# A change to a kernel

A Trainium2 kernel in raw Bass. Each change is traced through the code before it is run; then its result is given, and at the end why.

## The inputs

From the reference program:

~~~python
D_MODEL = 1024
BATCH = 1
SEQ = 256
DEPTH = 1
CHUNK = 64
D_PLE = 256
D_FF = 2816
D_CONV = 512
CONV_WIDTH = 31
N_HEADS_GLA = 4
D_GLA_K = 256
D_GLA_V = 512
HEAD_K = D_GLA_K // N_HEADS_GLA
HEAD_V = D_GLA_V // N_HEADS_GLA
GATE_RANK = 16
GATE_TAU = 16.0
D_MIX = D_CONV + D_GLA_V
D_IN = 2 * D_CONV + 2 * D_GLA_K + 2 * D_GLA_V + GATE_RANK
EPS = 1e-6
SPLIT_POINTS = (
    D_CONV,
    2 * D_CONV,
    2 * D_CONV + D_GLA_K,
    2 * D_CONV + 2 * D_GLA_K,
    2 * D_CONV + 2 * D_GLA_K + D_GLA_V,
    2 * D_CONV + 2 * D_GLA_K + 2 * D_GLA_V,
)
DEPTH_2 = 2
N_MIXERS = 2
N_A_LAYERS = (DEPTH_2 + 1) // 2
N_B_LAYERS = DEPTH_2 // 2
DA_HEADS = 8
DA_HEAD_DIM = 64
DA_V_DIM = 2 * DA_HEAD_DIM
Q_BLOCK = 128
REL_BUCKETS = 32
REL_MAX_EXACT = REL_BUCKETS // 2
REL_MAX_DIST = 128
SGU_CHUNK = 128
SGU_WIDTH = D_MODEL
SGU_GROUPS = 8
SGU_GROUP_DIM = SGU_WIDTH // SGU_GROUPS
N_MOD = 9
NEG_INF = -1e30
_drawn_inputs = setup_inputs
def setup_inputs(seed=0):
    out = dict(first_inputs(seed))
    for name, value in second_inputs(seed + 1).items():
        if name != "x":
            out[name + "_2"] = value
    return out
def setup_inputs(seed=0):
    import zlib
    import numpy as np
    out = dict(_drawn_inputs(seed))
    spreads = {}
    factors = {'conv_b': 3.447,
     'conv_ln_g': 2.671,
     'conv_ln_b': 7.12,
     'gate_b': 4.303,
     'gla_norm': 3.338,
     'ffn2_norm': 3.454,
     'ple_norm': 7.244,
     'ln_ffn1_2': 2.74,
     'ln_ffn2_2': 2.715,
     'attn_q_norm_2': 4.396,
     'attn_k_norm_2': 4.265,
     'attn_lq1_2': 64.0,
     'attn_lk1_2': 4.642,
     'attn_lq2_2': 48.104,
     'attn_subln_2': 12.989,
     'sgu_ln_g_2': 3.65,
     'sgu_ln_b_2': 25.606,
     'sgu_b_s_2': 2.712,
     'attn_lk2_2': 8.0}
    for name, (base, spread) in spreads.items():
        noise = np.random.default_rng([zlib.crc32(name.encode()), seed]).standard_normal(out[name].shape)
        drawn = base * np.exp(spread * noise) if base else spread * noise
        out[name] = __import__('jax').numpy.asarray(drawn.astype(out[name].dtype))
    for name, factor in factors.items():
        out[name] = (out[name] * factor).astype(out[name].dtype)
    return out
~~~

## The kernel

This version passes the check below. Parts that the changes do not touch are left out, as marked.

~~~python
from contextlib import ExitStack
import numpy as np
import concourse.bass as bass
from concourse import mybir
ALU = mybir.AluOpType
ACT = mybir.ActivationFunctionType
F32 = mybir.dt.float32
F32R = mybir.dt.float32r
I32 = mybir.dt.int32
AX_X = mybir.AxisListType.X
P = 128
T = 256
D = 1024
KT = D // P
F = 2816
NC = 256
STEPS = F // NC
# ... lines 18 to 20 left out
CONV = 31
# ... lines 22 to 24 left out
HA = 8
HEAD_SCALE = CHUNK ** -0.5
FILL = 2
LN_EXP = "natural_log_exp_and_others"
NB = 32
# ... lines 30 to 38 stand in the diff
assert sum(ROWS) == F // P and CH == 2 * D
STAGES = [("ffn", FFN_CHUNKS), ("mix", 14), ("ffn", FFN_CHUNKS), ("ple", 5), ("renorm", 0),
          ("ffn", FFN_CHUNKS), ("attn", 16), ("ffn", FFN_CHUNKS), ("renorm", 0),
          ("ffn", FFN_CHUNKS), ("sgu", 12), ("ffn", FFN_CHUNKS), ("renorm", 0)]
BASE = [sum(c for _, c in STAGES[:n]) for n in range(len(STAGES))]
TOTAL = sum(c for _, c in STAGES)
DEFER = (2, 7, 9, 11)
DEF_NO = [sum(m in DEFER for m in range(n)) for n in range(len(STAGES))]
# ... lines 47 to 51 left out
JOINT = [n > 0 and STAGES[n - 1][0] == "renorm" for n in range(len(STAGES))]
# ... lines 53 to 55 left out
AFTER_NO = [sum(AFTER_FFN[:n]) for n in range(len(STAGES))]
UP_NO = [sum(STEPS - (m in DEFER) for m in range(n) if STAGES[m][0] == "ffn") for n in range(len(STAGES))]
GATE_NO = [(STEPS - 1) * f for f in FFN_NO]
def rows_of(a):
    return KT if a < GATED else ROWS[(a - GATED) % 3]
def width(c):
    for n, (kind, count) in enumerate(STAGES):
# ... lines 63 to 80 stand in the diff
NCOLS = _at
X_PARTS = 4
SKEW = 384
def two_blocks(nc, a, out):
    with ExitStack() as ctx:
        def sb(name, shape, dt=F32):
            return ctx.enter_context(nc.sbuf_tensor(name, shape, dt))
        def sem(name):
            return ctx.enter_context(nc.semaphore(name))
# ... lines 90 to 93 left out
        xs = sb("xs", [P, 2, KT, T + 2], F32R)
        xs_hi, xs_lo = xs[:, 0, :, 0:T], xs[:, 1, :, 0:T]
# ... lines 96 to 103 stand in the diff
        cols = sb("cols_sb", [P, NCOLS])
        consts = sb("consts_sb", [P, 6, P])
        tri, low_mask, up_mask, ident, causal, pair_ones = (consts[:, i, :] for i in range(6))
        ones_d = sb("ones_d", [P, P])
        ones_c = sb("ones_c", [P, P])
        ones_v = sb("ones_v", [P, P])
        ones_1 = sb("ones_1", [P, P])
# ... lines 111 to 117 stand in the diff
        joint_g = sb("joint_g", [P, 2 * KT])
        joint_a = sb("joint_a", [P, 2 * KT])
# ... lines 120 to 150 left out
        q_s, k_s, log_a, e_pos, e_neg, k_exp = (carve(2 * T) for _ in range(6))
# ... lines 152 to 155 left out
        ln_mean_s, ln_rstd_s = carve(T), carve(T)
# ... lines 157 to 163 stand in the diff
        bias_t = carve(HA * SKEW).rearrange("p (h j) -> p h j", h=HA)
        top[0] = 0
        q_raw, k_raw, qk_sq, q_n, k_n = (carve(2 * T) for _ in range(5))
        va = carve(2 * T).rearrange("p (a n) -> p a n", a=2)
        logit = [carve(2 * SKEW).rearrange("p (c j) -> p c j", c=2) for _ in range(2)]
# ... lines 169 to 186 left out
        banks8 = ctx.enter_context(nc.psum_tensor("banks8", [P, 8, 2 * T], F32))
        bank = [banks8[:, i, :] for i in (0, 1, 2, 3, 4, 6, 5, 7)]
        GATE_UP_AT, DOWN_AT = (4, 6, 2), (6, 0, 4, 2)
# ... lines 190 to 194 left out
        raw_in = [sem(f"raw_in{i}") for i in range(SLOTS)]
        first_in = [sem(f"first_in{g}") for g in range(3)] + [raw_in[0]]
        first_hi, first_lo = sem("first_hi"), sem("first_lo")
        hi_ready, lo_ready, chunks_done = (sem(s) for s in ("hi_ready", "lo_ready", "chunks_done"))
        x_in = [sem(f"x_in{i}") for i in range(X_PARTS)]
        x_ready, sq_ready, ss_ready = sem("x_ready"), sem("sq_ready"), sem("ss_ready")
        log_ready, rstd_ready, t_ready = sem("log_ready"), sem("rstd_ready"), sem("t_ready")
        xhi_ready, xs_ready, sq_added = sem("xhi_ready"), sem("xs_ready"), sem("sq_added")
# ... lines 203 to 212 stand in the diff
        memsets, dve_chain = sem("memsets"), sem("dve_chain")
        out_done = sem("out_done")
        S = {}
        def ev(name):
            if name not in S:
                S[name] = sem(name)
            return S[name]
# ... lines 220 to 223 left out
        def modc(layer, m, k, n=1):
            return mod[:, layer, 8 * m + k:8 * m + k + n]
        def norm_cols(n):
# ... lines 227 to 231 left out
            layer, j = (0, n - 5) if n < 8 else (1, n - 9)
# ... lines 233 to 247 left out
        def sides(a):
            at = GATE_UP_AT[a % 3]
            return banks8[:, at:at + 2, 0:T], banks8[:, at:at + 2, T:2 * T]
        def two(t):
            return t[:, :].rearrange("p (a n) -> p a n", a=2)
# ... lines 253 to 261 stand in the diff
        OUT_BANK = [2, 4, 5, 0]
        @block.sync
        def _(sp):
            def load(c, src):
# ... lines 266 to 271 left out
                if c >= SLOTS:
                    sp.wait_ge(lo_ready, c - SLOTS + 1)
                sp.dma_start(raw[:, s, 0:width(c)].rearrange("p (k n) -> p k n", k=src.shape[1]), src)\
                    .then_inc(raw_in[s], 16)
            def over_k(w, at):
# ... lines 277 to 290 stand in the diff
                    w_in, w_down = a[f"ffn{f + 1}_w_in"][0], a[f"ffn{f + 1}_w_out"][0]
                    return w_in[:, 0:F], w_in[:, F:2 * F], w_down
                layer, j = (f - 2) // 2, f % 2 + 1
                return tuple(a[f"ffn{j}_{w}_2"][layer] for w in ("wg", "wu", "wd"))
            def ffn(n):
                gate, up, down = ffn_weights(n)
                f, c0 = FFN_NO[n], BASE[n]
                for i in range(FFN_CHUNKS):
                    if i < GATED:
                        load(c0 + i, over_k((gate, up)[i % 2], i // 2 * NC))
                    else:
                        pair, part = divmod(i - GATED, 3)
                        k0 = sum(ROWS[:part]) * P
                        w = down[k0:k0 + ROWS[part] * P, pair * NC:(pair + 1) * NC]
                        load(c0 + i, w.rearrange("(k p) n -> p k n", p=P))
# ... lines 306 to 320 stand in the diff
            sp.dma_start(cols[:, :], a["cols"]).then_inc(cols_in, 16)
            for n, (kind, _) in enumerate(STAGES):
# ... lines 323 to 325 left out
                elif kind == "mix":
                    for j, at in enumerate(MIX_COLS):
# ... lines 328 to 349 left out
            for k in range(0, KT, KT // X_PARTS):
                sp.wait_ge(x_ready, 8 * (len(STAGES) - 1) + k + KT // X_PARTS)
                sp.dma_start(out[:, k:k + KT // X_PARTS, :], x[:, k:k + KT // X_PARTS, :]).then_inc(out_done, 16)
            sp.wait_ge(out_done, 16 * X_PARTS)
        @block.gpsimd
        def _(pool):
            pool.memset(eps_col[:, :], EPS).then_inc(memsets, 1)
            pool.memset(one_col[:, :], 1.0).then_inc(memsets, 1)
            pool.memset(ones_d[:, :], 1.0 / D).then_inc(memsets, 1)
# ... lines 359 to 361 left out
            pool.memset(zero_col[:, :], 0.0).then_inc(memsets, 1)
# ... lines 363 to 384 left out
            pool.wait_ge(x_ready, 8 * 2)
# ... lines 386 to 389 left out
            for lo, n, at in ((SKEW - T, T, 0), (0, P, P)):
                src = bass.AP(skewed.tensor, P - 1 + at, [[SKEW - 1, P], [P * SKEW, HA], [1, n]])
# ... lines 392 to 400 left out
        def _(act):
# ... lines 402 to 424 left out
            def u_high(n, d, k):
                scale, shift = norm_cols(d)
# ... lines 427 to 439 left out
            def norm(n):
# ... lines 441 to 443 left out
                if not JOINT[n]:
# ... lines 445 to 474 left out
                    act.activation(rstd[:, 0:T], rstd[:, 0:T], ACT.Exp, scale=-0.5).then_inc(rstd_ready, 1)
# ... lines 476 to 478 left out
                for k in range(KT):
# ... lines 480 to 488 left out
                    if shift is None:
                        act.activation(xs_hi[:, k, :], xn[:, k, :], ACT.Copy).then_inc(xhi_ready, 1)
                    else:
                        act.activation(xs_hi[:, k, :], xn[:, k, :], ACT.Identity, bias=shift(k)).then_inc(xhi_ready, 1)
                if JOINT[n]:
                    act.wait_ge(ss_ready, n + 1)
                    total = bank[1][:, 0:T]
                    act.activation(rstd[:, T:2 * T], total, ACT.Ln, bias=eps_col[:, :]).then_inc(log_ready, 1)
                    act.wait_ge(log_ready, n + 1)
                    act.activation(rstd[:, T:2 * T], rstd[:, T:2 * T], ACT.Exp, scale=-0.5).then_inc(rstd_ready, 1)
            def ffn(n):
                f, c0 = FFN_NO[n], BASE[n]
                s0 = STEPS * f
# ... lines 502 to 504 left out
                def gate_low(s):
                    act.wait_ge(chunks_done, c0 + 2 * s + 1)
                    act.wait_ge(gu_ready, s0 + s)
                    act.activation(two(silu_g), sides(2 * s)[1], ACT.Copy).then_inc(gate_copied, 1)
                def silu_of_sum(s):
                    act.wait_ge(gate_summed, GATE_NO[n] + s)
                    act.activation(silu_g[:, :], silu_g[:, :], ACT.Silu).then_inc(silu_done, 1)
                def up_low(s):
                    act.wait_ge(chunks_done, c0 + 2 * s + 2)
                    if s0 + s:
                        act.wait_ge(gulo_ready, s0 + s)
                    act.activation(two(gu), sides(2 * s + 1)[1], ACT.Copy).then_inc(up_copied, 1)
# ... lines 517 to 543 stand in the diff
                        half = silu_g[:, j * T:(j + 1) * T]
                        bias = zero_col[:, :] if norm_cols(n)[1] is None else u_bias[:, 0, j, :]
                        ins = act.activation(half, half, ACT.Silu, bias=bias)
                    ins.then_inc(silu_done, 1)
                else:
                    split(c0 + 2)
# ... lines 550 to 556 stand in the diff
                        act.activation(lam_e[:, :], bank[1][:, SKEW:SKEW + 2], ACT.Exp).then_inc(ev("lam_exp"), 1)
                        at = COLS["final_norm"][0]
                        act.activation(joint_g[:, :], cols[:, at:at + 2 * KT], ACT.Square).then_inc(ev("joint_sq"), 1)
                        act.wait_ge(ev("joint_sq"), 1)
                        act.activation(joint_g[:, :], joint_g[:, :], ACT.Sqrt, bias=eps_col[:, :])\
# ... lines 562 to 564 left out
                for a in range(2, GATED + 1):
                    if a % 2:
                        gate_low(a // 2)
                    elif a > 2 or not d:
                        up_low(a // 2 - 1)
                    split(c0 + a + 2)
                    if a % 2:
# ... lines 572 to 578 stand in the diff
                    if a == GATED + 1 and f == 1:
                        act.wait_ge(ev("p_in"), 16)
# ... lines 581 to 587 stand in the diff
                split(c + 3)
                for pair, s in ((0, c + 4), (1, c + 6)):
                    act.wait_ge(chunks_done, c + 2 * pair + 1)
                    if pair:
                        act.wait_ge(ev("glu_done"), 1)
                    act.activation(silu_g[:, :], bank[1 + 2 * pair][:, :], ACT.Sigmoid).then_inc(ev("conv_sig"), 1)
# ... lines 594 to 598 left out
                act.activation(q_s, bank[4][:, :], ACT.Copy, scale=HEAD_SCALE).then_inc(ev("qk_copied"), 1)
                split(c + 7)
                act.wait_ge(chunks_done, c + 6)
                act.activation(k_s, bank[5][:, :], ACT.Copy).then_inc(ev("qk_copied"), 1)
                act.wait_ge(ev("glr_done"), 1)
                act.wait_ge(ev("glr_ones"), 1)
                act.activation(glr[0:16, :], bank[MISC][0:16, 0:T], ACT.Copy).then_inc(ev("glr_copied"), 1)
# ... lines 606 to 613 left out
                act.activation(e_neg, e_pos, ACT.Exp, scale=-1.0).then_inc(ev("la_act"), 1)
                act.wait_ge(ev("la_act"), 2)
                act.activation(e_pos, e_neg, ACT.Ln, bias=one_col[:, :]).then_inc(ev("la_act"), 1)
# ... lines 617 to 622 left out
                act.activation(e_neg, bank[MISC][:, :], ACT.Exp, scale=-1.0).then_inc(ev("e_done"), 1)
                split(c + 10)
                act.wait_ge(ev("cum_end"), 1)
                for i in range(8):
                    act.activation(k_exp[:, i * CHUNK:(i + 1) * CHUNK], bank[MISC][:, i * CHUNK:(i + 1) * CHUNK],
                                   ACT.Exp, scale=-1.0, bias=cum_end[:, i:i + 1]).then_inc(ev("k_exp"), 1)
                act.activation(decay, cum_end, ACT.Exp).then_inc(ev("decay"), 1)
                for m in range(2):
                    act.wait_ge(chunks_done, c + 9 + m)
                    act.activation(silu_r[:, 2 * m:2 * m + 2, :], bank[2 + m][:, :].rearrange("p (a n) -> p a n", a=2),
                                   ACT.Silu).then_inc(ev("silu_r"), 1)
# ... lines 634 to 642 left out
                for par, r in enumerate(o_rstd):
                    act.wait_ge(ev("o_ms"), par + 1)
                    act.activation(r, bank[4 + par][:, :], ACT.Ln, bias=eps_col[:, :]).then_inc(ev("o_log"), 1)
                    act.wait_ge(ev("o_log"), par + 1)
                    act.activation(r, r, ACT.Exp, scale=-0.5).then_inc(ev("o_rstd"), 1)
                for h in range(HG):
                    act.wait_ge(cs_t, h + 1)
                    act.activation(cs_hi[:, 4 + h, :], xn[:, 4 + h, :], ACT.Copy).then_inc(cs_hi_ready, 1)
# ... lines 651 to 656 left out
                for k in range(CT):
                    act.wait_ge(ev("ln_t"), k + 1)
                    act.activation(xn[:, k, :], conv_y[:, k, :], ACT.Silu, scale=col("conv_ln_g", k),
                                   bias=col("conv_ln_b", k)).then_inc(ev("ln_silu"), 1)
# ... lines 661 to 680 left out
            def attention(n):
                c = BASE[n]
                def heads(i, j):
                    e = 2 * i + j
                    for m in range(4):
                        comp, part = m % 2, m // 2
                        act.wait_ge(ev("peak"), 2 * e + part + 1)
                        seg = logit[j][:, comp, (P if part else 0):(SKEW if part else P)]
                        act.activation(seg, seg, ACT.Exp, bias=peak[j][:, m:m + 1],
                                       accum_out=total[j][:, m:m + 1]).then_inc(ev("exp"), 1)
                def turned(i, j):
                    act.wait_ge(ev("turned"), 2 * i + j + 1)
                    act.activation(attn_t, bank[MISC][:, 0:SKEW], ACT.Copy).then_inc(ev("turned_copied"), 1)
# ... lines 694 to 780 left out
            def gating(n):
# ... lines 782 to 790 left out
                for j in range(4):
# ... lines 792 to 794 left out
                    if j == 0:
                        for t in range(2):
                            act.wait_ge(ev("v_centred"), 2)
                            act.activation(xn[:, 0:4, :] if t == 0 else xn[:, 4:8, :],
                                           v_g[:, t, :].rearrange("p (a n) -> p a n", a=4), ACT.Square,
                                           accum_out=v_var[:, t:t + 1]).then_inc(ev("v_sq"), 1)
                        act.wait_ge(ev("v_sq"), 2)
                        act.activation(v_rt, v_var, ACT.Sqrt, scale=1.0 / D, bias=eps_col[:, :]).then_inc(ev("v_rt"), 1)
# ... lines 803 to 805 left out
                for k in range(KT):
                    act.wait_ge(cs_t, 12 + k + 1)
                    act.activation(cs_hi[:, k, :], xn[:, k, :], ACT.Copy).then_inc(cs_hi_ready, 1)
# ... lines 809 to 817 left out
        def _(dve):
# ... lines 819 to 839 left out
            def u_low(m, k):
                scale, shift = norm_cols(m)
# ... lines 842 to 854 left out
            def renormed(n, root):
                scale, _ = norm_cols(n)
                for k in range(KT):
                    dve.scalar_tensor_tensor(out=x[:, k, :], in0=x[:, k, :], scalar=scale(k), in1=root,
                                             op0=ALU.mult, op1=ALU.mult).then_inc(x_ready, 1)
            def norm(n):
                scale, shift = norm_cols(n)
                if n == 0:
                    dve.wait_ge(cols_in, 16)
                    first_low(0)
# ... lines 865 to 870 stand in the diff
                if STAGES[n][0] == "renorm":
# ... lines 872 to 889 left out
            def ffn(n):
                f, c0 = FFN_NO[n], BASE[n]
                s0 = STEPS * f
                d = n in DEFER
                def gate_sum(s):
                    dve.wait_ge(gate_copied, GATE_NO[n] + s)
                    dve.tensor_tensor(two(silu_g), sides(2 * s)[0], two(silu_g), ALU.add).then_inc(gate_summed, 1)
                def gu_mul(s):
                    done = UP_NO[n] + s + 1 - d
                    dve.wait_ge(up_copied, done)
                    dve.tensor_tensor(two(gu), sides(2 * s + 1)[0], two(gu), ALU.add).then_inc(up_summed, 1)
                    dve.wait_ge(up_summed, done)
                    dve.wait_ge(silu_done, s0 + s + 1)
                    dve.tensor_tensor(gu[:, :], gu[:, :], silu_g[:, :], ALU.mult).then_inc(gu_ready, 1)
# ... lines 904 to 923 stand in the diff
                        (lambda k: half_g[:, layer, 8 * (j // 2) + k:8 * (j // 2) + k + 1])
                    layer, j = (0, n - 5) if n < 8 else (1, n - 9)
                    for side in range(2):
                        for k in ks:
                            if side:
                                dve.wait_ge(side_added, KT * f + k + 1)
                            elif k == KT - 1:
                                dve.wait_ge(chunks_done, c0 + FFN_CHUNKS)
                            elif k == KT - 2:
                                dve.wait_ge(tile_done, f + 1)
                            else:
                                dve.wait_ge(chunks_done, c0 + GATED + 3 * (k // 2) + 3)
                            src = banks8[:, DOWN_AT[k // 2] + k % 2, side * T:(side + 1) * T]
                            dve.scalar_tensor_tensor(out=x[:, k, :], in0=src, scalar=factor(k), in1=x[:, k, :],
                                                     op0=ALU.mult, op1=ALU.add)\
                                .then_inc(x_ready if side else side_added, 1)
# ... lines 940 to 942 left out
                def early(pair):
# ... lines 944 to 947 left out
                    if plain:
                        dve.wait_ge(ev("plain_sq"), 8 * (nxt // 8) + 2 * pair + 2)
# ... lines 950 to 962 left out
                if d:
                    dve.wait_ge(gulo_ready, s0)
                    u_scale(n, 1, gu)
                    split(c0 + 3)
                    dve.wait_ge(silu_done, s0 + 1)
                    dve.wait_ge(u_scaled, 2 * DEF_NO[n] + 2)
                    for j in range(2):
                        half = slice(j * T, (j + 1) * T)
                        bias = zero_col[:, :] if norm_cols(n)[1] is None else u_bias[:, 1, j, :]
# ... lines 972 to 974 left out
                else:
# ... lines 976 to 979 left out
                    if JOINT[n]:
                        dve.wait_ge(t_ready, 8 * SPLIT_NO[n] + 8)
                        dve.wait_ge(rstd_ready, n + 1)
                        renormed(n - 1, rstd[:, T:2 * T])
# ... lines 984 to 996 stand in the diff
                        split(c0 + a + 2)
                        ada_part(steps)
                        gu_low(a // 2 - 1)
                    elif a <= GATED:
                        gate_sum(a // 2)
                        split(c0 + a + 2)
                        ada_part(steps)
                    else:
                        pair, part = divmod(a - GATED, 3)
# ... lines 1006 to 1038 left out
                link(dve.tensor_scalar(sub_g[:, :], col("attn_subln_2"), 1.0 - LAMBDA_INIT, None, ALU.mult))
# ... lines 1040 to 1044 left out
            def residual(n, done, banks=range(4), ks=range(KT), adds=True):
                kind = STAGES[n][0]
                layer, j = (0, n - 5) if n < 8 else (1, n - 9)
                for k in ks:
                    if k % 2 == 0:
                        dve.wait_ge(*done(k // 2))
                    src = bank[banks[k // 2]][:, (k % 2) * T:(k % 2 + 1) * T]
# ... lines 1052 to 1057 left out
                    dve.scalar_tensor_tensor(out=x[:, k, :], in0=src, scalar=factor, in1=x[:, k, :],
                                             op0=ALU.mult, op1=ALU.add).then_inc(x_ready, 1)
                    if adds and k % 2 == 0 and k > 1:
                        add_squares(n + 1, k // 2 - 1)
            def projected(n, c):
                done = lambda b: (chunks_done, c + b + 1)
# ... lines 1064 to 1072 left out
                residual(n, done, ks=range(6, KT), adds=False)
                u_low(d, 6)
                u_low(d, 7)
# ... lines 1076 to 1082 stand in the diff
                    at = COLS[g][0] + 8 * layer
                    link(dve.scalar_tensor_tensor(out=a_col[:, layer, 8 * j:8 * j + 8],
                                                  in0=modc(layer, 3 * j + 1, 0, 8), scalar=one_col[:, :],
                                                  in1=cols[:, at:at + 8], op0=ALU.add, op1=ALU.mult))
                if part == 0:
                    at = COLS["final_norm"][0] + 8 * layer
                    link(dve.tensor_tensor(joint_a[:, 8 * layer:8 * layer + 8], a_col[:, layer, 0:8], cols[:, at:at + 8],
                                           ALU.mult))
                link(dve.tensor_scalar(half_g[:, layer, 8 * part:8 * part + 8], modc(layer, 6 * part + 2, 0, 8),
                                       0.5, None, ALU.mult))
            conv_step = [0]
            def conv(count):
                for _ in range(count):
# ... lines 1096 to 1098 left out
                    pair, j, k = i // (2 * CONV), (i % (2 * CONV)) // 2, i % 2
                    k += 2 * pair
                    src = glu[:, k, j:j + T]
                    w = col("conv_w", k * CONV + j)
                    if j == 0:
                        dve.wait_ge(ev("glu_done"), pair + 1)
# ... lines 1105 to 1111 left out
            def mix(n):
# ... lines 1113 to 1115 left out
                def gated(pair):
                    dve.wait_ge(ev("glu_pad"), 1)
                    dve.wait_ge(ev("conv_sig"), pair + 1)
                    dve.wait_ge(chunks_done, c + 2 * pair + 2)
# ... lines 1120 to 1222 left out
            def attention(n):
                c = BASE[n]
                def scored(i, j):
# ... lines 1226 to 1228 left out
                    for comp in range(2):
                        dve.wait_ge(ev("logits"), e + 1)
                        src = bank[(0 if e == 7 else 4) + comp]
# ... lines 1232 to 1368 left out
        def _(pe):
# ... lines 1370 to 1456 left out
            def norm(n, after=False, within=False):
# ... lines 1458 to 1466 left out
                if AFTER_FFN[n] and d is None:
                    pe.wait_ge(x_ready, 8 * (n - 1) + 4)
                def plain(ks):
                    for k in ks:
# ... lines 1471 to 1473 left out
                            pe.wait_ge(ev("plain_sq"), 8 * (n // 8) + k + 1)
# ... lines 1475 to 1483 stand in the diff
                        pe.wait_ge(sq_added, 3 * PAIRED_NO[n] + k // 2 + 1)
# ... lines 1485 to 1487 left out
                                    skip_group_check=True)
# ... lines 1489 to 1495 stand in the diff
            def ffn(n):
                f, c0 = FFN_NO[n], BASE[n]
# ... lines 1498 to 1521 stand in the diff
                    wide_u(slot(0), GATE_UP_AT[0], n, True).then_inc(chunks_done, 1)
                    norm(n - JOINT[n], within=True)
# ... lines 1524 to 1527 left out
                else:
# ... lines 1529 to 1531 left out
                    if n == 0:
# ... lines 1533 to 1535 left out
                                  skip_group_check=True).then_inc(ev("lam_sum"), 1)
                        pe.wait_ge(ev("table_in"), 32)
# ... lines 1538 to 1544 stand in the diff
                    elif a >= 3:
                        pe.wait_ge(silu_done, s0 + a // 2)
                    wide_joined(slot(a), GATE_UP_AT[a % 3], n, False)
                if JOINT[n]:
                    pe.wait_ge(log_ready, n + 1)
# ... lines 1550 to 1558 stand in the diff
                    order = [(r, nb) for nb in range(2) for r in range(rows)] if last else \
                        [(r, nb) for r in range(rows) for nb in range(2)]
                    for r, nb in order:
                        k = k0 + r
                        if pair == 0 and nb == 0 and (k % 2 == 0):
                            pe.wait_ge(gulo_ready, s0 + k // 2 + 1)
                        ins = joined(banks8[:, DOWN_AT[pair] + nb, :], slot(a), r, nb, g_pair[:, :, k, :], k == 0,
# ... lines 1566 to 1700 left out
            def attention(n):
# ... lines 1702 to 1717 left out
                def turn(i, j):
                    e = 2 * i + j
                    pe.wait_ge(ev("attn"), 2 * e + 2)
                    if e:
                        pe.wait_ge(ev("turned_copied"), e)
                    if j == 0 and i in (1, 2):
                        pe.wait_ge(ev("sub_kept"), i)
                    for m in range(3):
                        ins = pe.matmul(bank[MISC][:, m * P:(m + 1) * P], attn[:, m * P:(m + 1) * P], ident,
                                        is_transpose=True, start=(m == 0), stop=True, skip_group_check=True)
                    ins.then_inc(ev("turned"), 1)
# ... lines 1729 to 1904 left out
def kernel(**inputs):
    import concourse.bacc as bacc
    from concourse.bass_utils import run_bass_kernel_spmd
    a = {k: np.asarray(v) for k, v in inputs.items()}
    def tiles(v):
# ... lines 1910 to 1915 stand in the diff
    consts, one_hot = shape_constants()
    arrays = {
        "x": a["x"][0].reshape(T, KT, P).transpose(2, 1, 0),
        "p": a["p"][0, 0].reshape(T, 2, P).transpose(2, 1, 0),
        "cols": np.concatenate([tiles(parts[k]) for k in COLS], 1),
        "lam": np.stack([a[k][0] for k in ("attn_lq1_2", "attn_lk1_2", "attn_lq2_2", "attn_lk2_2")], 1),
# ... lines 1922 to 1938 left out
~~~

## The check

Each version is built for the chip and then run in the instruction-level simulator with its race detector on. The run must end, and the outputs must be finite and agree with the reference within bounds. A version can fail by a data race, a semaphore race, a deadlock, NaN or inf, wrong values, a read of memory that it has not written, or a refusal by the build. The simulator fills memory that was never written with NaN and refuses most reads of bytes that still belong to an earlier tile.

## Change 1, to the kernel above

~~~diff
--- before.py
+++ after.py
@@ -30,9 +30,11 @@
 LAMBDA_INIT = 0.2
 FLT_MAX = float(np.finfo(np.float32).max)
 TINY = 1e-36
-ADA_W = 512
-ADA_FFN = 9 * D // ADA_W // 2
-ADA_PER = KT - 1
+QUADS = 4
+ADA_W = 9 * D // 2 // QUADS
+ADA_T = D // (P // QUADS)
+ADA_RING = 3
+ADA_TILES = ADA_W // P
 GATED = 2 * STEPS
 ROWS = (6, 8, 8)
 FFN_CHUNKS = GATED + 4 * len(ROWS)
@@ -63,18 +65,17 @@
         if kind == "ffn" and BASE[n] <= c < BASE[n] + count:
             return rows_of(c - BASE[n]) * NC
     return CH
-ADA_STEPS = {a: 3 if a % 2 else 2 if a in (8, 14, 20) else 1 for a in range(3, GATED)}
-ADA_STEPS.update({23: 4, 24: 3, 26: 4, 27: 3, 29: 4, 30: 3})
-_slots = [a for a in sorted(ADA_STEPS) for _ in range(ADA_STEPS[a])]
-assert len(_slots) == ADA_PER * ADA_FFN
-ADA_FROM, ADA_HALF, ADA_TO = ([_slots[ADA_PER * b + k] for b in range(ADA_FFN)] for k in (0, 2, ADA_PER - 1))
-ADA_BLOCKS = 2 * ADA_FFN
+ADA_STEPS = {a: 1 for a in range(3, GATED)}
+ADA_STEPS.update({23: 2, 24: 2, 26: 2, 27: 2, 29: 2, 30: 2, 32: 1})
+ADA_SLOT = [a for a in sorted(ADA_STEPS) for _ in range(ADA_STEPS[a])]
+assert len(ADA_SLOT) == ADA_T
+MOD_AT = {1: 0, 5: 1, 6: 2, 10: 3}
 COLS = {}
 _at = 0
 for _name, _n in [("ffn1_norm", 8), ("mix_norm", 8), ("ffn2_norm", 8), ("ple_norm", 8), ("final_norm", 8),
                   ("ln_out_2", 16), ("ln_ffn1_2", 16), ("ln_mix_2", 16), ("ln_ffn2_2", 16),
                   ("conv_b", 4), ("conv_ln_g", 4), ("conv_ln_b", 4), ("gla_norm", 4), ("conv_w", 4 * CONV),
-                  ("attn_q_norm_2", 1), ("attn_k_norm_2", 1), ("attn_subln_2", 1), ("c_2", 8),
+                  ("attn_q_norm_2", 1), ("attn_k_norm_2", 1), ("attn_subln_2", 1), ("c_2", ADA_T),
                   ("ada_b_2", 144)]:
     COLS[_name] = (_at, _n)
     _at += _n
@@ -96,8 +97,8 @@
         u_bias = sb("u_bias", [P, 2, 2, 1])
         xn = sb("xn", [P, KT, T])
         ub = sb("ub", [P, KT, T])
-        ada = sb("ada", [P, 2, 4 * ADA_W])
-        ada_acc = [sb(f"ada_acc{i}", [P, ADA_W]) for i in range(2)]
+        ada_flat = sb("ada", [P, 4 * D])
+        ada_acc = sb("ada_acc", [P, ADA_W])
         silu_g = sb("silu_g", [P, 2 * T])
         gu = sb("gu", [P, 2 * T])
         rstd = sb("rstd", [P, 2 * T])
@@ -111,7 +112,7 @@
         eps_col = sb("eps_col", [P, 1])
         one_col = sb("one_col", [P, 1])
         zero_col = sb("zero_col", [P, 1])
-        c_act = sb("c_act", [P, KT])
+        c_act = sb("c_act", [P, ADA_T])
         mod = sb("mod", [P, 2, 72])
         a_col = sb("a_col", [P, 2, 3 * KT])
         half_g = sb("half_g", [P, 2, 2 * KT])
@@ -157,7 +158,6 @@
         cum_end = carve(8)
         decay = carve(8)
         assert top[0] <= KEPT
-        ada_flat = ada[:, :, :].rearrange("p a n -> p (a n)")
         q_dec, k_neg, q_neg, k_pos, k_end = (ada_flat[:, i * 2 * T:(i + 1) * 2 * T] for i in range(5))
         silu_r = ada_flat[:, 10 * T:14 * T].rearrange("p (c t) -> p c t", c=4)
         top[0] = KEPT
@@ -203,10 +203,10 @@
         u_read, u_scaled = sem("u_read"), sem("u_scaled")
         silu_done, gu_ready, guhi_ready, gulo_ready = (sem(s) for s in ("silu_done", "gu_ready", "guhi_ready", "gulo_ready"))
         tile_done, side_added = sem("tile_done"), sem("side_added")
-        ada_in = [sem("ada_in0"), sem("ada_in1")]
+        ada_in = [sem(f"ada_in{i}") for i in range(ADA_RING)]
         gate_copied, gate_summed, up_copied, up_summed = \
             (sem(s) for s in ("gate_copied", "gate_summed", "up_copied", "up_summed"))
-        ada_first, ada_step, ada_summed, ada_stored = (sem(s) for s in ("ada_first", "ada_step", "ada_summed", "ada_stored"))
+        ada_step, ada_summed, ada_stored = (sem(s) for s in ("ada_step", "ada_summed", "ada_stored"))
         sq_folded, plain_added = sem("sq_folded"), sem("plain_added")
         cs_t, cs_hi_ready, cs_ready = sem("cs_t"), sem("cs_hi_ready"), sem("cs_ready")
         cols_in, consts_in = sem("cols_in"), sem("consts_in")
@@ -253,9 +253,8 @@
         def stat_banks(n):
             m = n + 1 if n + 1 < len(STAGES) and JOINT[n + 1] else n
             return (0, 1) if STAGES[m][0] == "ffn" else (STAT, MISC)
-        def turn_bank(b):
-            at = ADA_TO[b] + 2
-            return banks8[:, 1 if at < GATED + len(ROWS) else 2 if at < FFN_CHUNKS - len(ROWS) else 6, :]
+        def ada_slot(i):
+            return ada_flat[:, i % ADA_RING * ADA_W:(i % ADA_RING + 1) * ADA_W]
         MIX_COLS = [512, 0, 768, 256, 1024, 1280, 1536, 1792, 2048, 2304]
         SUB_BANK = [6, 6, 3, 3]
         Q_AT, K_AT, V_AT = [0, 2, 5, 8], [1, 4, 7, 10], [3, 6, 9, 11]
@@ -277,14 +276,14 @@
                 return w[:, at:at + NC].rearrange("(k p) n -> p k n", p=P)
             def over_f(w, at):
                 return w[at:at + NC, :].rearrange("(j p) n -> p j n", p=P)
-            def load_ada(f, b, half):
-                done = b + ADA_FFN * f
-                if done:
-                    sp.wait_ge(ada_step, ADA_PER * (done - 1) + (ADA_PER if half else 3))
-                at = (b + f % 2 * ADA_FFN) * ADA_W
-                src = a["ada_w_2"][f // 2, half * 512:(half + 1) * 512, at:at + ADA_W]
-                sp.dma_start(ada[:, half, :].rearrange("p (k n) -> p k n", k=4),
-                             src.rearrange("(k p) n -> p k n", p=P)).then_inc(ada_in[half], 16)
+            def load_ada(f, i):
+                step = ADA_T * f + i
+                if step >= ADA_RING:
+                    sp.wait_ge(ada_step, step - ADA_RING + 1)
+                w = a["ada_w_2"][f // 2, i * P // QUADS:(i + 1) * P // QUADS, f % 2 * QUADS * ADA_W:(f % 2 + 1) * QUADS * ADA_W]
+                for q in range(QUADS):
+                    sp.dma_start(ada_slot(step)[q * P // QUADS:(q + 1) * P // QUADS, :], w[:, q * ADA_W:(q + 1) * ADA_W])\
+                        .then_inc(ada_in[step % ADA_RING], 16)
             def ffn_weights(n):
                 f = FFN_NO[n]
                 if f < 2:
@@ -306,15 +305,13 @@
                     if f >= 4:
                         continue
                     if i == 4:
-                        if f:
-                            sp.wait_ge(x_ready, 8 * (n - JOINT[n]))
-                        load_ada(f, 0, 0)
-                        load_ada(f, 0, 1)
-                    for b in range(1, ADA_FFN):
-                        if ADA_HALF[b - 1] == i - 5:
-                            load_ada(f, b, 0)
-                        if ADA_TO[b - 1] == i - 5:
-                            load_ada(f, b, 1)
+                        if f == 1:
+                            sp.wait_ge(x_ready, 8 * n)
+                        for step in range(ADA_RING):
+                            load_ada(f, step)
+                    for step in range(ADA_RING, ADA_T):
+                        if ADA_SLOT[step - ADA_RING] == i - 5:
+                            load_ada(f, step)
             for i in range(X_PARTS):
                 k = slice(i * KT // X_PARTS, (i + 1) * KT // X_PARTS)
                 sp.dma_start(x[:, k, :], a["x"][:, k, :]).then_inc(x_in[i], 16)
@@ -517,27 +514,6 @@
                 def gu_high(s):
                     act.wait_ge(gu_ready, s0 + s + 1)
                     act.activation(g_pair[:, 0, 2 * s:2 * s + 2, :], two(gu), ACT.Copy).then_inc(guhi_ready, 1)
-                def ada_product(b):
-                    done = b + ADA_FFN * f
-                    act.wait_ge(ada_in[0], 16 * (done + 1))
-                    act.wait_ge(ev("c_act"), 1)
-                    if done > 1:
-                        act.wait_ge(ada_summed, done - 1)
-                    act.activation(ada_acc[done % 2][:, :], ada[:, 0, 0:ADA_W], ACT.Identity, scale=c_act[:, 0:1],
-                                   bias=zero_col[:, :]).then_inc(ada_first, 1)
-                def ada_store(b):
-                    done, at = b + ADA_FFN * f, 4 * (b + f % 2 * ADA_FFN)
-                    act.wait_ge(ada_summed, done + 1)
-                    for j in range(4):
-                        part = turn_bank(b)[:, j * P:(j + 1) * P]
-                        ins = act.activation(part, part, ACT.Copy, accum_out=mod[:, f // 2, at + j:at + j + 1])
-                    ins.then_inc(ada_stored, 1)
-                def ada_work(a):
-                    for b in range(ADA_FFN) if f < 4 else ():
-                        if ADA_TO[b] + 2 == a:
-                            ada_store(b)
-                        if ADA_FROM[b] == a:
-                            ada_product(b)
                 if d:
                     act.wait_ge(u_scaled, 2 * DEF_NO[n] + 1)
                     for j in range(2):
@@ -550,7 +526,7 @@
                     act.wait_ge(chunks_done, c0 + 1)
                     act.activation(two(silu_g), sides(0)[0], ACT.Silu).then_inc(silu_done, 1)
                     if n == 0:
-                        act.activation(c_act[:, :], cols[:, COLS["c_2"][0]:COLS["c_2"][0] + KT], ACT.Silu)\
+                        act.activation(c_act[:, :], cols[:, COLS["c_2"][0]:COLS["c_2"][0] + ADA_T], ACT.Silu)\
                             .then_inc(ev("c_act"), 1)
                         act.wait_ge(ev("lam_sum"), 1)
                         act.wait_ge(ev("rows_copied"), 1)
@@ -572,7 +548,6 @@
                         silu_of_sum(a // 2)
                     else:
                         gu_high(a // 2 - 1)
-                    ada_work(a)
                 act.preload_act_table_set(LN_EXP)
                 for a in range(GATED + 1, FFN_CHUNKS):
                     split(c0 + a + 2)
@@ -581,7 +556,6 @@
                         act.activation(p_hi[:, :, :], ub[:, 0:2, :], ACT.Copy).then_inc(ev("p_hi"), 1)
                     if (a - GATED) % 3 == 1 and a > GATED + 3:
                         early(n + 1, (a - GATED) // 3 - 1)
-                    ada_work(a)
             def mix(n):
                 c = BASE[n]
                 split(c + 2)
@@ -865,6 +839,8 @@
                     first_low(1)
                 if n + 1 < len(STAGES) and JOINT[n + 1]:
                     return
+                if n in MOD_AT:
+                    modulation(MOD_AT[n] // 2, MOD_AT[n] % 2)
                 if n in DEFER:
                     split(BASE[n] + 2)
                 dve.wait_ge(rstd_ready, n + 1 - JOINT[n])
@@ -904,20 +880,23 @@
                 def gu_low(s):
                     dve.wait_ge(guhi_ready, s0 + s + 1)
                     low(g_pair[:, 1, 2 * s:2 * s + 2, :], two(gu), g_pair[:, 0, 2 * s:2 * s + 2, :]).then_inc(gulo_ready, 1)
-                ada_at = [ADA_FFN * f * ADA_PER]
+                ada_at = [ADA_T * f]
                 def ada_part(count):
                     for _ in range(count if f < 4 else 0):
-                        done, k = ada_at[0] // ADA_PER, ada_at[0] % ADA_PER + 1
-                        if k == 1:
-                            dve.wait_ge(ada_first, done + 1)
+                        step = ada_at[0]
+                        i = step - ADA_T * f
+                        w, by = ada_slot(step), c_act[:, i:i + 1]
+                        dve.wait_ge(ada_in[step % ADA_RING], 16 * QUADS * (step // ADA_RING + 1))
+                        if i:
+                            dve.wait_ge(ada_step, step)
+                            ins = dve.scalar_tensor_tensor(out=ada_acc[:, :], in0=w, scalar=by, in1=ada_acc[:, :],
+                                                           op0=ALU.mult, op1=ALU.add)
                         else:
-                            dve.wait_ge(ada_step, ada_at[0])
-                        if k == 4:
-                            dve.wait_ge(ada_in[1], 16 * (done + 1))
-                        acc = ada_acc[done % 2][:, :]
-                        dve.scalar_tensor_tensor(out=acc, in0=ada[:, k // 4, k % 4 * ADA_W:(k % 4 + 1) * ADA_W],
-                                                 scalar=c_act[:, k:k + 1], in1=acc, op0=ALU.mult, op1=ALU.add)\
-                            .then_inc(ada_step, 1)
+                            dve.wait_ge(ev("c_act"), 1)
+                            if f:
+                                dve.wait_ge(ada_summed, f)
+                            ins = dve.tensor_scalar(ada_acc[:, :], w, by, None, ALU.mult)
+                        ins.then_inc(ada_step, 1)
                         ada_at[0] += 1
                 def two_sided(ks):
                     factor = (lambda k: 0.5) if n < 5 else \
@@ -984,13 +963,12 @@
                 for a in range(2, FFN_CHUNKS):
                     steps = ADA_STEPS.get(a, 0)
                     if a == FFN_CHUNKS - 1:
-                        if f < 4:
-                            modulation(f // 2, f % 2)
                         early(2)
                         fold(xn, sq_added, 3 * PAIRED_NO[nxt], sq_folded, 2 * AFTER_NO[nxt])
                         if plain:
                             fold(ub, plain_added, 0, ev("plain_folded"), 0)
                         split(c0 + a + 2)
+                        ada_part(steps)
                     elif a <= GATED and a % 2 == 0:
                         if a > 2 or not d:
                             gu_mul(a // 2 - 1)
@@ -1076,7 +1054,14 @@
                 add_squares(n + 1, 2)
                 split(c + 5)
             def modulation(layer, part):
-                dve.wait_ge(ada_stored, ADA_FFN * (2 * layer + part + 1))
+                f = 2 * layer + part
+                dve.wait_ge(ada_summed, f + 1)
+                made = mod[:, layer, 36 * part:36 * part + 36].rearrange("p (q b) -> p b q", q=QUADS)
+                for j, b in enumerate((4, 5, 6)):
+                    n0, n1 = 4 * j, min(4 * j + 4, ADA_TILES)
+                    turned = banks8[:, b, 0:(n1 - n0) * P].rearrange("p (b q k) -> p b q k", b=n1 - n0, q=QUADS)
+                    dve.tensor_reduce(made[:, n0:n1, :], turned, AX_X, ALU.add).then_inc(ada_stored, 1)
+                dve.wait_ge(ada_stored, 3 * (f + 1))
                 at, n0, n1 = COLS["ada_b_2"][0] + 72 * layer, 36 * part, 36 * part + 36
                 link(dve.tensor_tensor(mod[:, layer, n0:n1], mod[:, layer, n0:n1], cols[:, at + n0:at + n1], ALU.add))
                 for j, g in list(enumerate(("ln_ffn1_2", "ln_mix_2", "ln_ffn2_2")))[part:2 * part + 1]:
@@ -1475,9 +1460,19 @@
                         ins = pe.matmul(bank[misc][:, 0:T], ones_d[:, :], ub[:, k, :], start=(k == 0), stop=(k == KT - 1),
                                         skip_group_check=True)
                     return ins
+                def turn(f):
+                    pe.wait_ge(ada_step, ADA_T * (f + 1))
+                    for b in range(ADA_TILES):
+                        o = banks8[:, 4 + b // 4, b % 4 * P:(b % 4 + 1) * P]
+                        ins = pe.matmul(o, ada_acc[:, b * P:(b + 1) * P], ident, is_transpose=True, start=(b % 4 == 0),
+                                        stop=True, skip_group_check=True)
+                    ins.then_inc(ada_summed, 1)
                 for k in [0, 6, 7] if AFTER_FFN[n] else [0, 2, 4, 6, 7] if PAIRED[n] else range(KT):
                     if n == 4 and k == 6:
                         plain(range(2))
+                    if k == KT - 1 and n in MOD_AT:
+                        pe.wait_ge(x_ready, 8 * (n - 1) + 6)
+                        turn(MOD_AT[n])
                     if AFTER_FFN[n] and k == 0:
                         pe.wait_ge(sq_folded, 2 * AFTER_NO[n] + 2)
                     elif PAIRED[n] and k < 6:
@@ -1489,7 +1484,9 @@
                 ins.then_inc(ss_ready, 1)
                 if joint:
                     plain([0, 6, 7] if AFTER_FFN[n] else range(2, KT)).then_inc(ss_ready, 1)
-                elif n and not after and d is None:
+                    if n == 4:
+                        turn(MOD_AT[5])
+                elif n and not after and d is None and n not in MOD_AT:
                     for _ in range(FILL):
                         pe.matmul(bank[MISC][:, :], ones_d[:, :], consts[:, 0:4, :], start=True, stop=True,
                                   skip_group_check=True)
@@ -1498,24 +1495,6 @@
                 s0 = STEPS * f
                 def slot(a):
                     return (c0 + a) % SLOTS
-                def turn(b):
-                    done, o = b + ADA_FFN * f, turn_bank(b)
-                    at = ADA_TO[b] + 2
-                    pe.wait_ge(ada_step, ADA_PER * (done + 1))
-                    if done:
-                        pe.wait_ge(ada_stored, done)
-                    if at >= FFN_CHUNKS - len(ROWS):
-                        pe.wait_ge(x_ready, 8 * n + 2)
-                    elif at >= GATED + len(ROWS):
-                        pe.wait_ge(silu_done, s0 + STEPS)
-                    for j in range(4):
-                        ins = pe.matmul(o[:, j * P:(j + 1) * P], ada_acc[done % 2][:, j * P:(j + 1) * P], ident,
-                                        is_transpose=True, start=(j == 0), stop=True, skip_group_check=True)
-                    ins.then_inc(ada_summed, 1)
-                def turned(a):
-                    for b in range(ADA_FFN) if f < 4 else ():
-                        if ADA_TO[b] + 2 == a:
-                            turn(b)
                 if n in DEFER:
                     arrived(c0)
                     pe.wait_ge(x_ready, 8 * (n - 1 - JOINT[n]) + 4)
@@ -1538,7 +1517,6 @@
                         pe.matmul(bank[1][0:HA, 0:SKEW], table, one_hot, start=False, stop=True, skip_group_check=True)\
                             .then_inc(ev("rows_mm"), 1)
                 for a in range(3 if n in DEFER else 1, GATED):
-                    turned(a)
                     arrived(c0 + a)
                     if a >= 3 and a % 2 == 0:
                         pe.wait_ge(gu_ready, s0 + a // 2 - 1)
@@ -1550,9 +1528,6 @@
                 pe.wait_ge(gu_ready, s0 + STEPS - 1)
                 for a in range(GATED, FFN_CHUNKS):
                     pair, part = divmod(a - GATED, 3)
-                    turned(a)
-                    if pair in (1, 3) and part == 0 and f < 4:
-                        pe.wait_ge(ada_stored, ADA_FFN * f + sum(at + 2 < a for at in ADA_TO))
                     arrived(c0 + a)
                     k0, rows = sum(ROWS[:part]), ROWS[part]
                     last = a == FFN_CHUNKS - 1
@@ -1910,6 +1885,7 @@
         v = v.reshape(-1, P)
         return v.T
     parts = {k: a[k] for k in COLS}
+    parts["c_2"] = np.tile(a["c_2"].reshape(ADA_T, 1, P // QUADS), (1, QUADS, 1))
     parts["conv_w"] = a["conv_w"][0].T.reshape(CT, P, CONV).transpose(0, 2, 1)
     for k in ("attn_q_norm_2", "attn_k_norm_2"):
         parts[k] = np.concatenate([a[k][0], a[k][0]])
~~~

### Trace

1. Hunks in order.
 - Constants: QUADS=4, ADA_W=9*1024//2//4=1152, ADA_T=1024//32=32, ADA_RING=3, ADA_TILES=9.
 - ADA_STEPS gets new values, and ADA_SLOT replaces ADA_FROM, ADA_HALF and ADA_TO. MOD_AT is new. `c_2` becomes 32 columns wide.
 - `ada` becomes the flat `ada_flat` of 4096 floats, `ada_acc` one buffer of 1152, and `c_act` 32 columns.
 - Semaphores: `ada_in` becomes three and `ada_first` goes.
 - `turn_bank` goes and `ada_slot` comes.
 - SP: `load_ada(f, i)` issues four DMAs per step, and the issue points in the chunk loop change.
 - ACT: `ada_product`, `ada_store` and `ada_work` go, with their waits.
 - DVE: `modulation` moves into `norm`. `ada_part` now works per ring step, and `modulation` reduces PSUM banks 4, 5 and 6 into `mod`.
 - PE: `turn` moves into `norm`, writing banks 4 to 6, and the in-FFN turns go.
 - Host: `c_2` is tiled.

2. Shapes. The ring takes 3*1152=3456 floats, and `ada_flat` holds 4096. `silu_r` ends at 14*256=3584, which also fits. `ada_acc` grows from 2*512 to 1152 floats, and `cols` and `c_act` grow by 24 each, well under 1 KiB in all. Nine 128-wide transposes go to banks 4, 5 and 6 as 4, 4 and 1 tiles, 512 fp32 at most per bank. That agrees with the Trainium skill's PSUM page, where a bank is 2 KiB per partition.

3. Layout. Quadrant q at step i holds rows 32i..32i+31 and columns q*1152..q*1152+1151. `np.tile(a["c_2"].reshape(ADA_T, 1, P // QUADS), (1, QUADS, 1))` followed by `tiles` gives column i with c[32i+p%32] at partition p, so the scalar matches. After the transpose the free index of a tile is q*32+k. `"p (b q k) -> p b q k"` reduced over X sums the 32 partial products, and `"p (q b) -> p b q"` with b=9 puts block b of quadrant q at column 9q+b, which is 36 columns per part. Values are consistent.

4. Are the ring semaphores sound? Step s uses slot s%3, and its load waits for `ada_step` >= s-2, so step s-3 is done. Each step adds 4*16=64, and DVE waits `16 * QUADS * (step // ADA_RING + 1)`: step 0 needs 64, step 3 needs 128 on the same semaphore, and step 30 needs 64*11=704 on `ada_in[0]`. The next increments on a slot come only after the previous step is consumed, and the wait always takes the full count. No ambiguity. The suspicion closes.

5. Accumulator reuse. The first step of a pass with f>0 waits `ada_summed` >= f, and `turn` increments it after reading `ada_acc`. For f=0 the writer is `tensor_scalar`, after `ev("c_act")`, which ACT raises at n==0. Later steps wait `ada_step` >= step, the same-engine wait that the skill's VectorE page asks for. Closed.

6. Consumption schedule. STEPS=2816//256=11, GATED=22, FFN_CHUNKS=22+4*3=34. `range(3, GATED)` gives a=3..21, 19 steps. Then 23, 24, 26, 27, 29 and 30 give two each, 12, and 32 gives one. The total is 32, so the assert holds. ADA_SLOT by index: 0->3, 18->21, 19 and 20->23, 21 and 22->24, 23 and 24->26, 25 and 26->27, 27 and 28->29, 29 and 30->30, 31->32.

7. Is every step loaded? The loads stand inside `for i in range(FFN_CHUNKS)`, so i runs 0..33. At i=4 steps 0, 1 and 2 are issued. Later `if ADA_SLOT[step - ADA_RING] == i - 5: load_ada(f, step)`.
 - First: step 3 needs ADA_SLOT[0]=3, so i=8.
 - Middle: step 22 needs ADA_SLOT[19]=23, so i=28.
 - Step 28 needs ADA_SLOT[25]=27, so i=32. Step 29 needs ADA_SLOT[26]=27, also i=32.
 - Step 30 needs ADA_SLOT[27]=29, so i=34. Step 31 needs ADA_SLOT[28]=29, also i=34.
 The largest i-5 is 33-5=28, so no trip matches 29. Steps 30 and 31 are never loaded within an FFN.

8. Does the older form show that 34 is reachable? There the last block was b=8, triggered by ADA_TO[7], which is `_slots[55]`. The tail 23:4, 24:3, 26:4, 27:3, 29:4, 30:3 occupies indices 42..62, so index 55 falls in 27, giving i=32. The old triggers stayed inside the loop, and no trip beyond 33 was needed. The hunk lines from `load(c0 + i, ...)` to `load_ada(f, step)` are continuous, and after them comes the load of x, outside `ffn`. No other load of `ada_w_2` is printed.

9. Consequence in n=0. DVE performs steps 29 and 30 at a=30. Step 30 waits `ada_in[0]` >= 704. The loads of steps 0, 3, ..., 27 give ten times 64, that is 640. No other step of f=0 uses slot 0. The next load on that slot is step 33 in f=1, which SP issues only after `sp.wait_ge(x_ready, 8 * n)` and `ada_step` >= 31. `ada_step` stops at 30, so that load never comes. The branch that calls `ada_part` for a>22 is left out; if it did not call it, `ada_step` would stop lower still.

10. Either way PE at norm 1 executes `pe.wait_ge(ada_step, ADA_T * (f + 1))`, which needs 32, and DVE in `modulation(0, 0)` waits on `ada_summed` >= 1. With `ada_step` at most 30 neither proceeds, and x never finishes stage 1. This hang does not depend on timing.

11. Remaining places. The load for f=2 and f=3 no longer waits on x_ready; whether attention uses `ada_flat` is in lines left out. Mix writes `ada_flat` only after DVE's `ada_summed` wait, which follows the last ring read. At n=4 `turn(1)` follows the joint sums; the stat banks for that pair are 0 and 1, apart from banks 4 to 6. For n=10, `turn(3)` comes long after the FFN of n=7. None of these is reached before n=0 stalls.

12. Weighing. Operands look legal: DVE reads a single PSUM tensor in the reduce, and the transpose takes SBUF inputs, so no build refusal follows from the printed lines. The certain and earliest fault is the load schedule, which asks for chunk index 34 in a loop that ends at 33. The forecast is a hang in the first FFN, with DVE waiting for the eleventh fill of slot 0.

Verdict before the run: it deadlocks (chance of passing: 3 in 100).

### Result

The version deadlocked.

~~~text
DeadlockException: Deadlock detected!
simulate(): machine quiescent with 42 timeline(s) still parked — deadlock:
  core 0 I-1198: parked on SemWait { wait: SyncWait { sync_type: semaphore, id: 115, ant_name: Some("x_ready"), wait_mode: sem_ge_imm, wait_value: Some(16), wait_reg: None }, receive_overhead_ns: 8 }
  core 0 I-1481: parked on SemWait { wait: SyncWait { sync_type: semaphore, id: 115, ant_name: Some("x_ready"), wait_mode: sem_ge_imm, wait_value: Some(5), wait_reg: None }, receive_overhead_ns: 8 }
  core 0 I-277: parked on SemWait { wait: SyncWait { sync_type: semaphore, id: 109, ant_name: Some("lo_ready"), wait_mode: sem_ge_imm, wait_value: Some(34), wait_reg: None }, receive_overhead_ns: 0 }
  core 0 I-3817: parked on SemWait { wait: SyncWait { sync_type: semaphore, id: 132, ant_name: Some("ada_in0"), wait_mode: sem_ge_imm, wait_value: Some(704), wait_reg: None }, receive_overhead_ns: 11 }
  core 0 I-7499: parked on SemWait { wait: SyncWait { sync_type: semaphore, id: 109, ant_name: Some("lo_ready"), wait_mode: sem_ge_imm, wait_value: Some(34), wait_reg: None }, receive_overhead_ns: 29 }
[cut]
~~~

## Trying a fix

Steps 7 and 9 found this fault. The parked wait for `ada_in0` at 704 is DVE's step 30, the eleventh fill of slot 0; ten fills give 640. The repair can issue steps 30 and 31 by `i` = 33, the last trip, keeping the ring wait.

~~~diff
--- before.py
+++ after.py
@@ -311,5 +311,5 @@
                             load_ada(f, step)
                     for step in range(ADA_RING, ADA_T):
-                        if ADA_SLOT[step - ADA_RING] == i - 5:
+                        if min(ADA_SLOT[step - ADA_RING] + 5, FFN_CHUNKS - 1) == i:
                             load_ada(f, step)
             for i in range(X_PARTS):
~~~

Steps 30 and 31 now load at `i` = 33, after waits for `ada_step` at 28 and 29. DVE reaches both counts at a=29, which needs only chunks up to 31 and step 28, loaded at `i` = 32, so no new cycle arises. All earlier steps keep their trips. The remaining risk is a second fault in the moved `turn` or `modulation`, which use banks 4 to 6, while the bank numbers STAT and MISC are not printed; the dropped `FILL` suggests MISC was considered. Chance of passing: 86 in 100.

The patched version passed the check.

The run confirms that issuing steps 30 and 31 at `i` = 33 ends the deadlock and that no second fault shows in `turn` or `modulation`; the patched version was not run on a chip. The patch cures the fault: all 32 steps are loaded, and the ring wait stays. These two loads give up one trip of the five-trip distance. The forecast's remark that MISC was considered is a guess at left-out lines.

## Why change 1 failed

The rule, from the code and the message: a wait whose increments are never issued cannot pass. The Trainium skill's page on debugging hangs names unsatisfiable semaphore waits as a cause of hangs, so a chip would hang too (not run). Before the change, the last triggers of the block loads fell inside the chunk loop, so each block that DVE waited for was loaded.

The trace in hindsight. The forecast was right. Step 7 decided it, and step 9 gave the exact wait; the result confirms both.

Step 10 is false in "PE at norm 1 executes `pe.wait_ge(ada_step, ADA_T * (f + 1))`". Before that `turn`, the code waits `x_ready` >= 8 * 0 + 6 = 6, and the message shows `x_ready` still short of 5, so `turn` is not reached. DVE, held at its ring wait in the first FFN, does not reach `modulation` either.

In step 11, the claim that mix writes `ada_flat` only after the `ada_summed` wait rests on left-out lines. The failing run stopped too early to test it; the patch does not touch those lines, and the patched version passes. Step 9 named its own left-out branch, and the parked wait settles that `ada_part` is called there.

To carry over. When loads are issued from inside a chunk loop at an index shifted by a lookahead, check that the last shifted index still falls inside the loop, and count the fills issued per ring slot against the last wait on that slot's semaphore.
